# A change to a kernel

A Trainium2 kernel in raw Bass. Each change is traced through the code before it is run; then its result is given, and at the end why.

## The inputs

From the reference program:

~~~python
D_MODEL = 1024
BATCH = 1
SEQ = 1024
DEPTH = 1
N_META = 16
GRID_W = 64
HEAD_DIM = 64
N_Q_HEADS = 8
N_KV_HEADS = 2
GQA_GROUP = N_Q_HEADS // N_KV_HEADS
ATTN_WIDTH = N_Q_HEADS * HEAD_DIM
KV_WIDTH = N_KV_HEADS * HEAD_DIM
FOURIER_GROUPS = 8
FOURIER_GROUP_DIM = 64
FOURIER_WIDTH = FOURIER_GROUPS * FOURIER_GROUP_DIM
MIX_WIDTH = FOURIER_WIDTH + ATTN_WIDTH
IN_WIDTH = 2 * FOURIER_WIDTH + ATTN_WIDTH + 2 * KV_WIDTH + ATTN_WIDTH
SPLIT_POINTS = (FOURIER_WIDTH, 2 * FOURIER_WIDTH, 2 * FOURIER_WIDTH + ATTN_WIDTH,
                2 * FOURIER_WIDTH + ATTN_WIDTH + KV_WIDTH,
                2 * FOURIER_WIDTH + ATTN_WIDTH + 2 * KV_WIDTH)
Q_BLOCK = 128
ROPE_THETA = 10000.0
AXIS_ROT_DIM = HEAD_DIM // 2
AXIS_N_FREQ = AXIS_ROT_DIM // 2
EPS = 1e-6
PLE_DIM = 256
D_MIX = D_MODEL
RET_HEADS = 4
RET_HEAD_DIM = 128
RET_WIDTH = RET_HEADS * RET_HEAD_DIM
RET_CHUNK = 128
MLA_HEADS = 8
MLA_NOPE_DIM = 64
MLA_ROPE_DIM = 32
MLA_V_DIM = 64
MLA_Q_LORA = 384
def setup_inputs(seed=0):
    out = dict(first_inputs(seed))
    for name, value in second_inputs(seed + 1).items():
        if name != "x":
            out[name + "_2"] = value
    return out
def setup_inputs(seed=0):
    import zlib
    import numpy as np
    out = dict(_drawn_inputs(seed))
    spreads = {}
    factors = {'b_fmix': 3.725,
     'q_norm_g': 8.0,
     'k_norm_g': 8.0,
     'mla_q_norm_2': 7.703,
     'mla_kv_norm_2': 5.123,
     'ple_norm_2': 3.581,
     'b_ple_gate_2': 8.0,
     'ret_gn_w_2': 8.0}
    for name, (base, spread) in spreads.items():
        noise = np.random.default_rng([zlib.crc32(name.encode()), seed]).standard_normal(out[name].shape)
        drawn = base * np.exp(spread * noise) if base else spread * noise
        out[name] = __import__('jax').numpy.asarray(drawn.astype(out[name].dtype))
    for name, factor in factors.items():
        out[name] = (out[name] * factor).astype(out[name].dtype)
    return out
~~~

## The kernel

This version passes the check below. Parts that the changes do not touch are left out, as marked.

~~~python
from contextlib import ExitStack
import numpy as np
import concourse.bass as bass
from concourse import mybir
F32 = mybir.dt.float32
F32R = mybir.dt.float32r
BF16 = mybir.dt.bfloat16
I32 = mybir.dt.int32
ALU = mybir.AluOpType
ACT = mybir.ActivationFunctionType
AX = mybir.AxisListType
P = 128
T = 1024
META = 16
L = T + META
# ... lines 16 to 20 left out
NL = L // 2
# ... lines 22 to 29 left out
HALF = 512
# ... lines 31 to 33 left out
    at = len(LOADS)
# ... lines 35 to 60 left out
        self.sem, self.step, self.value, self.at, self.counted = sem, step, 0, {}, False
    def up(self, *names):
        self.value += self.step
        for n in names:
            assert not self.counted or self.at[n] == self.value, n
            self.at[n] = self.value
        return self.sem, self.step
    def on(self, name):
        return self.sem, self.at[name] if self.counted else self.at.get(name, self.step)
    def now(self):
        return self.sem, self.value
class Counting:
    def then_inc(self, sem, by):
        return self
    def wait_ge(self, sem, value):
        return self
# ... lines 77 to 79 left out
    tensor_copy = tensor_reduce = reciprocal = memset = dma_start = op
def two_block_kernel(nc, xT, pT, pos, slabs, cols, squares, rope1, dft, wf, cd, outT):
    with ExitStack() as ctx:
        base = 16512
        top = 207 * 1024
        def at(name, shape, dt, kb):
            size = int(np.prod(shape[1:])) * (2 if dt == BF16 else 4)
            assert int(kb * 1024) + size <= top, (name, kb, size)
            return nc.alloc_sbuf_tensor_at(name, shape, dt, offset=base + int(kb * 1024))
# ... lines 89 to 98 left out
        TINY = at("tiny", [P, 64], F32, 26.5)
        ONE = at("one", [P, 1], F32, 26.75)
# ... lines 101 to 103 left out
        XH = at("xh", [P, KT, L], F32R, 27)
        XL = at("xl", [P, KT, L], F32R, 59.5)
        X = at("x", [P, KT, L], F32, 92)
        FT = at("ft", [P, 4, 1042], F32, 92)
        K1 = at("k1", [P, L], F32, 112.75)
        V1 = at("v1", [P, L + META], F32, 117)
        Q1 = at("q1", [P, 4, T], F32, 121.25)
        TMP = [at(f"tmp{j}", [P, L], F32, 137.5 + 4.125 * j) for j in range(5)]
        COS1 = at("cos1", [P, L], F32, 158.25)
        SIN1 = at("sin1", [P, L], F32, 162.5)
        GT = at("gt", [P, KT, T], F32, 166.75)
        RS = at("rs", [P, L], F32, 199)
# ... lines 116 to 123 left out
        WBD = at("wbd", [P, 2, 4, P], F32, 158)
        GA = at("ga", [P, MT5, 512], F32, 27)
        GB = at("gb", [P, MT5, 512], F32, 37)
        QSB = at("qsb", [P, NL], F32, 203.5)
        PSB = at("psb", [P, NL], F32, 162.5)
        PTH = [at(f"pth{j}", [P, 8, HALF], F32R, (27, 68.25)[j]) for j in range(2)]
        PTL = [at(f"ptl{j}", [P, 8, HALF], F32R, (43, 84.25)[j]) for j in range(2)]
        PM = [at(f"pm{j}", [P, 4, META], F32, 205.75 + 0.25 * j) for j in range(2)]
# ... lines 132 to 137 stand in the diff
        QST = [at(f"qst{j}", [P, T], F32R, (199, 101.25)[j]) for j in range(2)]
        PB = [at(f"pb{j}", [P, T], F32, (154.75, 158.75, 112.75, 116.75)[j]) for j in range(4)]
        SMC = at("smc", [P, 2, 4 * META], F32, 203)
        OT = [at(f"ot{j}", [P, HALF], F32, 162.75 + 2 * j) for j in range(2)]
# ... lines 142 to 226 left out
        PS = [ctx.enter_context(nc.psum_tensor(f"ps{n}", [P, 2, HALF], F32)) for n in "abcd"]
        A, B, C, Dp = range(4)
        MUL, ADD, SUB, MAX = ALU.mult, ALU.add, ALU.subtract, ALU.max
        psum = signal("psum_written")
        acted = signal("act_written")
        vec = signal("dve_written")
        pooled = signal("pool_written")
# ... lines 234 to 243 left out
        def load(e, name, dst, src):
            e.dma_start(dst, src).then_inc(*landed[name].up("all"))
# ... lines 246 to 256 left out
        def pieces(p, m):
            (a, _, _), (b, _, _), (c, _, _) = thirds(p, m)
            return [(0, 352, a), (352, 352, b), (704, T - 704, c[:, 0:T - 704]), (T, META, c[:, T - 704:L - 704])]
# ... lines 260 to 264 left out
        def project(e, s, blocks, xh, xl, outs, name, hi=None, lo=None, m=P, used=True, between=None, total=None, n=0):
# ... lines 266 to 268 left out
            for blk, kt in blocks:
# ... lines 270 to 272 left out
                for pas, (lw, xx) in enumerate(((wh, xh), (wh, xl), (wl, xh))):
# ... lines 274 to 277 left out
                    for o, c0, cn in outs:
                        t = e.matmul(o, lhsT=lw, rhs=xx(kt, c0, cn), start=n == 0, stop=n == total - 1,
                                     skip_group_check=True)
# ... lines 281 to 283 left out
        def split(e, s):
# ... lines 285 to 288 left out
            e.tensor_tensor(WH[j][:, :], RAW[:, j, :], ONE[:, 0:1].to_broadcast([P, 1024]), MUL
# ... lines 290 to 306 left out
        def token_sums(e, pair, tile, rhs, w, name, meta=False, bank=0, first=True, last=True):
            n = 9 if meta else 8
            for c in range(n):
                rows = P if c < 8 else META
                t = e.matmul(PS[pair][0:rows, bank, c * w:c * w + w], lhsT=tile[:, c * P:c * P + rows], rhs=rhs,
                             start=first and c == 0, stop=last, skip_group_check=True)
            t.then_inc(*psum.up(name))
        def token_root(e, pair, n, w, name, meta=False, off=0, bank=0):
            o = 18 * off
            t = e.activation(TOK[:, o:o + 8 * w], PS[pair][:, bank, 0:8 * w], ACT.Sqrt, scale=1.0 / n, bias=col("eps"))
            if meta:
                m = slice(o + 8 * w, o + 9 * w)
                t = e.activation(TOK[0:META, m], PS[pair][0:META, 0, 8 * w:9 * w], ACT.Sqrt, scale=1.0 / n,
                                 bias=col("eps", 0, 0, META))
            t.then_inc(*acted.up(name))
        def token_reciprocal(e, w, name, meta=False, off=0):
            o = 18 * off
            t = e.reciprocal(TOK[:, o:o + 8 * w], TOK[:, o:o + 8 * w])
            if meta:
                m = slice(o + 8 * w, o + 9 * w)
                t = e.reciprocal(TOK[0:META, m], TOK[0:META, m])
            t.then_inc(*vec.up(name))
        def repeat(e, src, w, rb, name, meta=False):
            t = e.activation(rb.rearrange("p (c n) -> p c n", n=P // w),
                             src[:, 0:8 * w].unsqueeze(2).to_broadcast([P, 8 * w, P // w]), ACT.Copy)
            if meta:
                t = e.activation(RBM[0:META, :].rearrange("p (c n) -> p c n", n=P // w),
                                 src[0:META, 8 * w:9 * w].unsqueeze(2).to_broadcast([META, w, P // w]), ACT.Copy)
            t.then_inc(*acted.up(name))
        def spread(e, pair, rb, name, meta=None):
            for c in range(8):
                t = e.transpose(PS[pair][:, c // 4, (c % 4) * P:(c % 4) * P + P], rb[:, c * P:c * P + P], SQC[:, 0, :])
            if meta is not None:
                t = e.transpose(PS[meta][:, 0, 0:META], RBM[0:META, :], SQC[0:META, 0, 0:META])
            t.then_inc(*psum.up(name))
        def place_all(e, pair, src, name, meta=None):
# ... lines 343 to 361 left out
        def half_reciprocal(e, dst, h, name):
            e.reciprocal(mine4(dst, h), mine4(dst, h)).then_inc(*vec.up(name))
# ... lines 364 to 378 left out
        def act_norm1(e):
# ... lines 380 to 382 left out
            e.wait_ge(*landed["cols"].on("all"))
            e.activation(TINY[:, 0:1], col("eps"), ACT.Sqrt).then_inc(*acted.up("root table"))
            for kt in range(KT):
                e.wait_ge(*landed[f"x{kt}"].on("all"))
                if kt >= 5:
                    e.wait_ge(*vec.on(("x sum", kt - 4)))
                e.activation(x_square(kt), X[:, kt, :], ACT.Square).then_inc(*acted.up(("x sq", kt)))
# ... lines 390 to 403 left out
        def pe_norm1(e):
            e.wait_ge(*vec.on(("x sum", KT - 1)))
            e.wait_ge(*landed["squares"].on("all"))
# ... lines 407 to 409 left out
        def dve_norm1(e):
            fg = COLS[:, COL["final_g"]:COL["final_g"] + 8]
            e.wait_ge(*landed["cols"].on("all"))
            e.tensor_tensor(GSQ[:, :], fg, fg, MUL)
            e.tensor_tensor(GG, fg, COLS[:, COL["pre_mix"]:COL["pre_mix"] + 8], MUL).then_inc(*vec.up("gains"))
            for kt in range(1, KT):
# ... lines 416 to 418 left out
                e.tensor_tensor(TMP[4][:, :], TMP[4][:, :], x_square(kt), ADD).then_inc(*vec.up(("x sum", kt)))
# ... lines 420 to 434 left out
        def pool_norm1(e):
            e.memset(ONE[:, :], 1.0).then_inc(*pooled.up("one"))
            e.wait_ge(*pooled.on("one"))
# ... lines 438 to 440 left out
        def dve_f_in(e):
            x_ready(e)
            e.memset(FT[:, :, L:L + 2], 0.0).then_inc(*vec.up("ft zero"))
            for j in range(4):
                e.wait_ge(*psum.on(("f_in", j)))
                for c, n, o in pieces(*((A, C), (B, Dp))[j % 2]):
                    c = c + META if c < T else 0
# ... lines 448 to 451 left out
        def pe_f_in(e):
            e.wait_ge(*acted.on("x rs"))
            e.wait_ge(*split_done(S_IN1 + 1))
            for kt in range(KT):
                e.wait_ge(*acted.on(("x high", kt)))
                for pas in range(3):
                    if pas == 1:
                        e.wait_ge(*x_low(kt))
                    for j in range(2):
                        w = (WL if pas == 2 else WH)[j][:, kt * P:kt * P + P]
                        x = (XL if pas == 1 else XH)[:, kt, :]
                        for o, c0, cn in thirds(*((A, C), (B, Dp))[j]):
                            t = e.matmul(o, lhsT=w, rhs=x[:, c0:c0 + cn], start=kt == 0 and pas == 0,
                                         stop=kt == KT - 1 and pas == 2, skip_group_check=True)
# ... lines 466 to 473 left out
        def act_head_in(e, j):
# ... lines 475 to 487 left out
            w = L if j == 0 else T
# ... lines 489 to 507 left out
        def dve_turn(e, j):
            w, g = (L, "k_g") if j == 0 else (T, "q_g")
            t1 = turned_in(j)
            e.wait_ge(*acted.on(("head in", j)))
            if j == 0:
                e.wait_ge(*landed["cos1"].on("all"))
                e.wait_ge(*landed["sin1"].on("all"))
# ... lines 515 to 524 left out
            e.tensor_tensor(t1[:, 0:w], t1[:, 0:w], t2[:, 0:w], ADD).then_inc(*vec.up(("sum turned", j)))
# ... lines 526 to 528 left out
        def dve_head_out(e, j):
# ... lines 530 to 532 left out
            if j == 0:
                e.tensor_tensor(K1[:, T:L], t1[:, T:L], PS[Dp][:, 0, 0:META], MUL)
# ... lines 535 to 554 left out
        def act_heads(e):
# ... lines 556 to 559 left out
            t = e.activation(V1[:, L:L + META], o, ACT.Copy)
# ... lines 561 to 587 left out
        def act_gate(e, m):
# ... lines 589 to 595 left out
            e.activation(GTH[m % 2][:, :], both((A, B)[m % 2]), ACT.Tanh, scale=0.5).then_inc(*acted.up(("gate", m)))
        def dve_gate(e, m):
            e.wait_ge(*acted.on(("gate", m)))
            e.scalar_tensor_tensor(out=GT[:, m, :], in0=GTH[m % 2][:, :], scalar=1.0, in1=both((A, B)[m % 2]),
                                   op0=ADD, op1=MUL).then_inc(*vec.up(("gate", m)))
        def pe_mixes(e):
            e.wait_ge(*vec.on(("heads", 4)))
            e.wait_ge(*landed["wf"].on("all"))
            e.wait_ge(*landed["cd"].on("all"))
            for a in range(2):
                t = e.matmul(PS[C][:, a, :], lhsT=CD[:, a, :], rhs=WF[:, :], start=True, stop=True,
                             skip_group_check=True)
# ... lines 608 to 613 left out
        def dve_fold(e):
            e.wait_ge(*vec.on(("heads", 4)))
            e.tensor_tensor(FE[:, :, 0:NM], FT[:, :, 0:NM], FT[:, :, L:L - NM:-1], ADD)
            e.tensor_tensor(FO[:, :, 0:NM], FT[:, :, 0:NM], FT[:, :, L:L - NM:-1], SUB).then_inc(*vec.up("ft folded"))
# ... lines 618 to 628 left out
            return (A, B, C, Dp)[mt % 4]
        def four_pair(n):
            return (B, A)[n % 2] if n < 6 else (C, Dp)[n - 6]
        def fourier_free(e, n):
# ... lines 633 to 639 stand in the diff
            e.wait_ge(*vec.on(("gate", 7)))
            e.wait_ge(*vec.on("wbd"))
            for mt in range(MT5):
                w = min(P, NM - mt * P)
# ... lines 644 to 646 left out
                for a, F_ in enumerate((FE, FO)):
                    for ct in range(4):
                        t = e.matmul(PS[p][0:w, a, ct * P:ct * P + P], lhsT=F_[:, ct, mt * P:mt * P + w],
                                     rhs=WBD[:, a, ct, :], start=True, stop=True, skip_group_check=True)
                t.then_inc(*psum.up(("mixed", mt)))
            e.wait_ge(*acted.on(("mixed", MT5 - 1)))
            e.wait_ge(*landed["ct"].on("all"))
            e.wait_ge(*landed["st"].on("all"))
            for n in range(8):
# ... lines 656 to 666 left out
                c0, cn = h * (NL // 2), NL // 2
                for a, (G_, TB) in enumerate(((GA, CT), (GB, ST))):
                    for mt in range(MT5):
                        w = min(P, NM - mt * P)
                        t = e.matmul(PS[p][:, a, 0:cn], lhsT=G_[0:w, mt, dt * P:dt * P + P],
                                     rhs=TB[0:w, mt, c0:c0 + cn], start=mt == 0, stop=mt == MT5 - 1,
                                     skip_group_check=True)
                t.then_inc(*psum.up(("four", n)))
        def act_fourier(e):
# ... lines 676 to 681 left out
            for kv in range(2):
                mine, rest = slice(64 * kv, 64 * kv + 64), slice(64 - 64 * kv, 128 - 64 * kv)
                if kv == 0:
                    e.wait_ge(*vec.on(("heads", 0)))
                e.activation(KHH[kv][mine, :], K1[mine, :], ACT.Copy).then_inc(*acted.up(("k high", kv)))
                e.activation(KHH[kv][rest, :], K1[mine, :], ACT.Copy).then_inc(*acted.up(("k both", kv)))
# ... lines 688 to 699 left out
        def dve_fourier(e):
            for kv in range(2):
                mine, rest = slice(64 * kv, 64 * kv + 64), slice(64 - 64 * kv, 128 - 64 * kv)
                e.wait_ge(*acted.on(("k high", kv)))
                e.tensor_tensor(KLL[kv][mine, :], K1[mine, :], KHH[kv][mine, :], SUB)
                e.tensor_tensor(KLL[kv][rest, :], K1[mine, :], KHH[kv][mine, :], SUB).then_inc(*vec.up(("k low", kv)))
            dve_stage_first(e)
            for n in range(7):
                dve_four(e, n)
# ... lines 709 to 715 stand in the diff
            p = PS[four_pair(n)]
            k0 = META - 1 if h == 0 else 0
            k1 = cn if h == 0 else cn - 1
            e.wait_ge(*acted.on(("four", n)))
            e.scalar_tensor_tensor(out=PSB[:, 0:cn], in0=p[:, 0, 0:cn], scalar=col("b_fmix", dt), in1=QSB[:, 0:cn],
                                   op0=ADD, op1=SUB).then_inc(*vec.up(("four minus", n)))
            r0 = c0 + 1 + k0 - META
# ... lines 723 to 725 left out
            e.scalar_tensor_tensor(out=PSB[:, cn:2 * cn], in0=p[:, 0, 0:cn], scalar=col("b_fmix", dt),
                                   in1=QSB[:, 0:cn], op0=ADD, op1=ADD).then_inc(*vec.up(("four", n)))
            seg = GT[:, dt, T - (c0 + k1):T - (c0 + 1) + 1]
# ... lines 729 to 731 left out
        NU, NG = 64, 16
        LAG, AHEAD = 3, 7
        MXM, NB, RSA, RSM, RI = (TINY[:, 4 * n:4 * n + 4] for n in range(1, 6))
        MXT = TINY[:, 24:32]
        scale1 = HD ** -0.5
        v_both = [PS[C][:, :, :].rearrange("p a (k c) -> p (a k) c", c=P)[:, :, 64 * kv:64 * kv + 64] for kv in range(2)]
        v_meta = [PS[Dp][0:2 * META, 0, 64 * kv:64 * kv + 64] for kv in range(2)]
        def pe_values_in(e):
            for kt in range(8):
                e.transpose(PS[C][:, kt // 4, (kt % 4) * P:(kt % 4) * P + P], V1[:, kt * P:kt * P + P], SQC[:, 0, :])
            e.transpose(PS[Dp][0:2 * META, 0, 0:P], V1[:, T:L + META], SQC[:, 0, :]).then_inc(*psum.up("v turned"))
        def act_values_in(e):
            e.wait_ge(*psum.on("v turned"))
            for kv in range(2):
                e.activation(VS1[kv][:, 0:8, 0:64], v_both[kv], ACT.Copy)
                e.activation(VS1[kv][0:2 * META, 8, 0:64], v_meta[kv], ACT.Copy).then_inc(*acted.up(("v high", kv)))
        def dve_values_in(e):
            e.wait_ge(*acted.on(("v high", 1)))
            for kv in range(2):
                e.tensor_tensor(VS1[kv][:, 0:8, 64:128], v_both[kv], VS1[kv][:, 0:8, 0:64], SUB)
                t = e.tensor_tensor(VS1[kv][0:2 * META, 8, 64:128], v_meta[kv], VS1[kv][0:2 * META, 8, 0:64], SUB)
            t.then_inc(*vec.up("v low"))
        def dve_stage_first(e):
            e.tensor_scalar(QST[0][0:64, :], Q1[0:64, 0, :], 1.0, None, MUL).then_inc(*vec.up(("q high", 0)))
            e.wait_ge(*vec.on(("q high", 0)))
            e.tensor_tensor(QST[0][64:128, :], Q1[0:64, 0, :], QST[0][0:64, :], SUB).then_inc(*vec.up(("q", 0)))
        def pool_stage_high(e, n):
            tile, s = divmod(n, 2)
            mine = slice(64 * s, 64 * s + 64)
# ... lines 761 to 764 left out
            e.tensor_tensor(QST[s][mine, :], Q1[mine, tile, :], ONE[mine, 0:1].to_broadcast([64, T]), MUL
                            ).then_inc(*pooled.up(("q high", n)))
            e.wait_ge(*pooled.now())
        def pool_stage_low(e, n):
            tile, s = divmod(n, 2)
            mine, rest = slice(64 * s, 64 * s + 64), slice(64 - 64 * s, 128 - 64 * s)
            e.wait_ge(*pooled.now())
            e.tensor_tensor(QST[s][rest, :], Q1[mine, tile, :], QST[s][mine, :], SUB).then_inc(*pooled.up(("q", n)))
            e.wait_ge(*pooled.now())
        def staged(n):
            return (pooled if n else vec).on(("q", n))
        def pe_meta_scores(e, g):
            s = (g // 2) % 2
            e.wait_ge(*staged(g // 2))
# ... lines 779 to 791 stand in the diff
            s, qt = (u // 8) % 2, u % 8
            q = QST[s][:, qt * P:qt * P + P]
            if qt == 0:
                e.wait_ge(*staged(u // 8))
            if u >= 2:
                e.wait_ge(*acted.on(("exp", u - 2)))
            for h in range(2):
                c = slice(h * HALF, h * HALF + HALF)
                e.matmul(PS[u % 2][:, h, :], lhsT=q, rhs=KHH[s][:, c], start=True, stop=False, skip_group_check=True)
                t = e.matmul(PS[u % 2][:, h, :], lhsT=q, rhs=KLL[s][:, c], start=False, stop=True,
                             skip_group_check=True)
            t.then_inc(*psum.up(("s", u)))
        def pe_turns(e, u):
            e.wait_ge(*pooled.on(("p", u)))
            for h in range(2):
                if u >= 1:
                    e.wait_ge(*vec.on(("p low", u - 1, h)))
                for kt in range(4):
                    c = (4 * h + kt) * P
                    t = e.transpose(PS[C][:, h, kt * P:kt * P + P], PB[u % 4][:, c:c + P], SQC[:, 0, :])
# ... lines 812 to 818 stand in the diff
        def pe_values(e, g, third):
            s = (g // 2) % 2
            for n in range(6 * third, min(6 * third + 6, 17)):
                kt, hl = divmod(n, 2)
                rows = slice(0, P) if kt < 8 else slice(0, 2 * META)
# ... lines 824 to 830 left out
                t = e.matmul(PS[Dp][:, 1, :], lhsT=VS1[s][rows, kt, :], rhs=rh, start=n == 0, stop=n == 16,
                             skip_group_check=True)
# ... lines 833 to 847 left out
        def act_exps(e, u):
            v, g = u % 4, u // 4
            e.wait_ge(*vec.on(("bias", u)))
            if u >= 4:
                e.wait_ge(*psum.on(("turned", u - 4, 1)))
            e.activation(PB[v][:, :], both(u % 2), ACT.Exp, scale=scale1, bias=NB[:, v:v + 1],
                         accum_out=RSA[:, v:v + 1]).then_inc(*acted.up(("exp", u)))
            if v == 0 and g >= 2:
# ... lines 856 to 861 stand in the diff
                e.wait_ge(*psum.on(("turned", u, h)))
                if v == 0 and h == 0 and g >= 2:
                    e.wait_ge(*psum.on(("out", g - 2)))
# ... lines 865 to 875 stand in the diff
                if 0 <= u - LAG < NU:
                    act_parts(e, u - LAG)
                if u < NU:
                    act_exps(e, u)
                if u == 0:
                    act_four(e, 7)
                if g >= 0 and phase == 1:
# ... lines 883 to 885 left out
                    e.activation(PMT[:, :], PS[Dp][0:2 * META, 0, :], ACT.Copy).then_inc(*acted.up(("meta turned", g)))
                if g == NG - 1 and phase < 3:
                    act_first_half(e, phase)
                if g >= 0 and phase == 3:
                    s = (g // 2) % 2
                    mine, rest = slice(64 * s, 64 * s + 64), slice(64 - 64 * s, 128 - 64 * s)
# ... lines 892 to 908 stand in the diff
            e.tensor_reduce(MXM[:, v:v + 1], both(u % 2), AX.X, MAX).then_inc(*vec.up(("max", u)))
            e.wait_ge(*vec.on(("max", u)))
            e.tensor_scalar(NB[:, v:v + 1], MXM[:, v:v + 1], MXT[:, 4 * (g % 2) + v:4 * (g % 2) + v + 1], -scale1,
# ... lines 912 to 922 stand in the diff
                e.wait_ge(*acted.on(("p high", u, h)))
                e.tensor_tensor(PTL[g % 2][:, 4 * h:4 * h + 4, v * P:v * P + P],
                                PS[C][:, h, :].rearrange("p (k q) -> p k q", q=P),
                                PTH[g % 2][:, 4 * h:4 * h + 4, v * P:v * P + P], SUB
                                ).then_inc(*vec.up(("p low", u, h)))
        def dve_outputs(e, g):
# ... lines 929 to 936 stand in the diff
                if u < NU:
                    dve_maxima(e, u)
                if 0 < u - 1 < NU:
                    dve_norms(e, u - 1)
                if u == 0:
                    dve_norms(e, 0)
                    dve_four(e, 7)
# ... lines 944 to 950 stand in the diff
            e.wait_ge(*vec.on("v low"))
            for u in range(NU + AHEAD + 1):
# ... lines 953 to 961 stand in the diff
                    pool_stage_high(e, u // 8 + 1)
                if u < NU and u % 8 == 3 and u < NU - 8:
                    pool_stage_low(e, u // 8 + 1)
                if u >= AHEAD + 4 and (u - AHEAD) % 4 == 0:
                    pool_gate(e, (u - AHEAD) // 4 - 1)
# ... lines 967 to 973 stand in the diff
            e.wait_ge(*pooled.on(("meta high", g)))
            e.tensor_tensor(PMS[g % 2][:, :, META:2 * META], PM[g % 2][:, :, :], hi, SUB
                            ).then_inc(*pooled.up(("meta parts", g)))
        def pool_gate(e, g):
            tile, s, c0 = g // 4, (g // 2) % 2, (g % 2) * HALF
            mine = slice(64 * s, 64 * s + 64)
            seg = GT[mine, tile + 4, c0:c0 + HALF]
            e.wait_ge(*vec.on(("out", g)))
            e.wait_ge(*pooled.now())
            e.tensor_tensor(seg, OT[g % 2][mine, :], seg, MUL).then_inc(*pooled.up(("gated", g)))
# ... lines 984 to 1002 left out
        def dve_angles(e, inv, pi, ang, kround, red, name):
            e.tensor_scalar(ang, pi, col(inv), None, MUL).then_inc(*vec.up((name, 0)))
            e.wait_ge(*vec.on((name, 0)))
            e.tensor_scalar(kround, ang, 1.0 / TWO_PI, MAGIC, MUL, ADD).then_inc(*vec.up((name, 1)))
            e.wait_ge(*vec.on((name, 1)))
            e.tensor_scalar(kround, kround, MAGIC, None, SUB).then_inc(*vec.up((name, 2)))
            for n, c in enumerate((C1, C2, C3)):
                e.wait_ge(*vec.on((name, 2 + n)))
                e.scalar_tensor_tensor(out=red, in0=kround, scalar=-c, in1=ang if n == 0 else red, op0=MUL, op1=ADD
                                       ).then_inc(*vec.up((name, 3 + n)))
        def dve_angles_end(e, red, name):
            e.wait_ge(*vec.on((name, 5)))
            e.tensor_scalar(red, red, PI_LO, -PI_LO, ALU.min, MAX).then_inc(*vec.up((name, "red")))
        def act_table(e, CO, SI, ang, red, name):
# ... lines 1017 to 1020 left out
            e.activation(CO[:, :], ang, ACT.Sin, scale=-1.0, bias=col("halfpi")).then_inc(*acted.up((name, "cos")))
# ... lines 1022 to 1052 left out
        def act_out1(e):
            act_split_half(e, GT, 1, "mix1", range(KT - 1))
            e.wait_ge(*pooled.on(("gated", NG - 1)))
# ... lines 1056 to 1077 left out
        def sync_residual(e):
            e.wait_ge(*psum.on(("out", NG - 1)))
# ... lines 1080 to 1086 left out
        def act_h_roots(e, h):
# ... lines 1088 to 1090 left out
            e.activation(mine4(R12, h), mine4(R12, h), ACT.Sqrt, scale=1.0 / D, bias=col("eps")
# ... lines 1092 to 1098 left out
        def dve_out1(e):
            e.wait_ge(*psum.on(("out", NG - 1)))
            dve_split_half(e, GT, 0, "mix1", (0, 1))
            dve_outputs(e, NG - 1)
            dve_split_half(e, GT, 0, "mix1", range(2, KT))
            dve_split_half(e, GT, 1, "mix1")
            for n in range(16):
                h, m = divmod(n, 8)
                e.wait_ge(*psum.on(("out1", n)))
                e.wait_ge(*landed[f"h{m}"].on("all"))
                e.tensor_tensor(half(H[:, m, :], h), half(H[:, m, :], h), quarter(n), ADD).then_inc(*vec.up(("h1", n)))
                if n < 15:
                    dve_split(e, S_OUT1 + n + 2)
                if n == 2:
                    e.wait_ge(*landed["pos"].on("all"))
# ... lines 1114 to 1134 left out
                else:
                    e.wait_ge(*vec.on(("acc1", n - 1)))
                    e.tensor_tensor(half(ACC1, h), half(ACC1, h), half(RS1, n % 2), ADD)
                    e.scalar_tensor_tensor(out=half(ACC2, h), in0=half(RS1, n % 2), scalar=GSQ[:, m:m + 1],
                                           in1=half(ACC2, h), op0=MUL, op1=ADD).then_inc(*vec.up(("acc1", n)))
# ... lines 1140 to 1150 left out
        def dve_h_roots(e, h):
            r1, r12 = mine4(R1, h), mine4(R12, h)
            e.wait_ge(*acted.on(("r1 root", h)))
            e.reciprocal(r1, r1).then_inc(*vec.up(("r1", h)))
# ... lines 1155 to 1159 left out
            e.reciprocal(r12, r12).then_inc(*vec.up(("r12 over", h)))
            e.wait_ge(*vec.on(("r12 over", h)))
# ... lines 1162 to 1186 left out
        def pe_retention(e, h):
# ... lines 1188 to 1215 left out
            for n in range(NCH - 1):
                t = e.matmul(place(C, n), lhsT=RKN[:, n, :], rhs=RVN[:, n, :], start=True, stop=True,
                             skip_group_check=True)
            t.then_inc(*psum.up(("ret u", h)))
            e.wait_ge(*vec.on(("rq", h)))
            for n in range(NCH):
                t = e.matmul(place(Dp, n), lhsT=chunk(RK, n), rhs=chunk(RQ, n), start=True, stop=True,
                             skip_group_check=True)
# ... lines 1224 to 1231 left out
            for n in range(NCH):
                e.matmul(place(A, n), lhsT=RVN[:, n, :], rhs=chunk(RT1, n), start=n % 4 == 0, stop=False,
                         skip_group_check=True)
            e.wait_ge(*vec.on(("states", h)))
            for n in range(NCH):
                t = e.matmul(place(A, n), lhsT=chunk(RV, n), rhs=chunk(RRAW, n), start=False, stop=True,
                             skip_group_check=True)
# ... lines 1239 to 1244 left out
        def act_retention(e, h):
# ... lines 1246 to 1270 left out
            if h == 0:
                for m in range(KT):
                    e.wait_ge(*landed[f"spill{m}"].on("all"))
            else:
                e.wait_ge(*vec.on(("rg", h - 1)))
            e.activation(RTH[:, :], both(B), ACT.Tanh, scale=0.5).then_inc(*acted.up(("rg", h)))
# ... lines 1277 to 1284 left out
        def act_keys_in(e, h):
            e.wait_ge(*psum.on(("rk", h)))
            e.activation(RRAW[:, :], both(A), ACT.Copy, scale=ret_scale).then_inc(*acted.up(("rk in", h)))
# ... lines 1288 to 1303 left out
        def dve_turn2(e, dst, h, name):
# ... lines 1305 to 1309 left out
            e.tensor_tensor(dst[:, :], dst[:, :], RT1[:, :], ADD).then_inc(*vec.up((name, h)))
        def dve_retention(e, h):
# ... lines 1312 to 1336 left out
            if h == 0:
                e.wait_ge(*landed["rx"].on("all"))
# ... lines 1339 to 1356 left out
            if h in (1, 2):
                e.wait_ge(*acted.on(("lora", h)))
                e.tensor_tensor(LSQ[:, :], LSQ[:, :], RTH[:, :], ADD).then_inc(*vec.up("q sq two" if h == 1 else "q sq sum"))
# ... lines 1360 to 1362 left out
            if h == 1:
                e.wait_ge(*landed["pos2"].on("all"))
# ... lines 1365 to 1445 left out
        def dve_latents(e):
            e.wait_ge(*acted.on(("lora", 4)))
            e.tensor_tensor(LSQ[:, :], LSQ[:, :], RTH[:, :], ADD).then_inc(*vec.up("kv sq sum"))
# ... lines 1449 to 1455 left out
            e.wait_ge(*landed["mask"].on("all"))
# ... lines 1457 to 1463 left out
            e.tensor_tensor(KRR[64:96, :], KRR[64:96, :], LSQ[64:96, :], ADD).then_inc(*vec.up("kr"))
# ... lines 1465 to 1555 left out
        def pe_mla_scores(e, U):
# ... lines 1557 to 1571 left out
            for b in range((n + HALF - 1) // HALF):
# ... lines 1573 to 1577 left out
                t = e.matmul(o, lhsT=QL[:, q0:q0 + P], rhs=KH[:, c], start=False, stop=not diag,
                             skip_group_check=True)
# ... lines 1580 to 1585 left out
        def dve_mla_maxima(e, U):
            v, n = U % 4, U % 8 * P + P
            e.wait_ge(*psum.on(("ms", U)))
            e.tensor_reduce(MXM[:, v:v + 1], both(U % 2)[:, 0:n], AX.X, MAX).then_inc(*vec.up(("mmax", U)))
            e.wait_ge(*vec.on(("mmax", U)))
            e.tensor_scalar(NB[:, v:v + 1], MXM[:, v:v + 1], -scale2, None, MUL).then_inc(*vec.up(("mbias", U)))
        def act_mla_exps(e, U):
# ... lines 1593 to 1597 left out
            e.activation(LPB[u][:, 0:n], both(U % 2)[:, 0:n], ACT.Exp, scale=scale2, bias=NB[:, v:v + 1],
                         accum_out=RSA[:, v:v + 1]).then_inc(*acted.up(("mexp", U)))
        def dve_mla_norms(e, U):
            v = U % 4
            e.wait_ge(*acted.on(("mexp", U)))
            e.reciprocal(RI[:, v:v + 1], RSA[:, v:v + 1]).then_inc(*vec.up(("mone over", U)))
        def pool_mla_norms(e, U):
            v, n = U % 4, U % 8 * P + P
            e.wait_ge(*vec.on(("mone over", U)))
# ... lines 1607 to 1639 left out
        def pe_mla_out(e, U):
# ... lines 1641 to 1647 left out
            for kt in range(nk):
                c0 = max(0, kt - 4 * g) * P
# ... lines 1650 to 1653 left out
        def act_mla_out(e, U):
            h = U // 8
            mine, rest = slice(64 * (h % 2), 64 * (h % 2) + 64), slice(64 - 64 * (h % 2), 128 - 64 * (h % 2))
# ... lines 1657 to 1659 left out
            e.activation(MOT[mine, :], PS[Dp][rest, 1, :], ACT.Copy).then_inc(*acted.up(("mout", U)))
        def dve_mla_out(e, U):
            h, g = U // 8, U % 8 // 4
            mine = slice(64 * (h % 2), 64 * (h % 2) + 64)
# ... lines 1664 to 1862 left out
        def act_n3(e, m, h):
            e.wait_ge(*vec.on(("h2", m, h)))
            x = half(H[:, m, :], h)
            e.activation(half(MH[:, m, :], h), x, ACT.Copy, scale=col("pre_ffn", m)).then_inc(*acted.up(("n3 high", m, h)))
# ... lines 1867 to 1872 left out
        def dve_out2(e):
            dve_split_half(e, MX, 0, "mix2", LATE)
            dve_split_half(e, MX, 1, "mix2", EARLY + LATE)
            for n in range(16):
                h, m = divmod(n, 8)
                e.wait_ge(*acted.on(("o2 sq", n)))
                if m:
                    if m >= 2:
                        e.wait_ge(*vec.on(("acc3", n - 1)))
                    e.tensor_tensor(half(ACC3, h), half(ACC3, h), half(RS2, n % 2), ADD).then_inc(*vec.up(("acc3", n)))
# ... lines 1883 to 1904 left out
        def dve_h2(e, m, h):
# ... lines 1906 to 1909 left out
            e.wait_ge(*landed[f"h2{m}"].on("all"))
            e.wait_ge(*vec.on(("o2 normed", m, h)))
            e.tensor_tensor(x, x, o, ADD).then_inc(*vec.up(("h2", m, h)))
# ... lines 1913 to 1925 left out
        def dve_pair(e, m, h):
            e.wait_ge(*acted.on(("h2 sq", m + 1, h)))
            e.tensor_tensor(SQ8[:, m, :], SQ8[:, m, :], SQ8[:, m + 1, :], ADD).then_inc(*vec.up(("h2 pair", m, h)))
# ... lines 1929 to 1998 left out
                e.tensor_tensor(WRF[n % NW][:, :], x, y, WEIGHTS[product(n)][2]).then_inc(*pooled.up(("sum", n)))
        def act_high(e, n):
# ... lines 2001 to 2010 left out
            e.activation(WRH[n % NW][:, :], x, ACT.Copy).then_inc(*acted.up(("high part", n)))
        def pool_low(e, n):
            e.wait_ge(*acted.on(("high part", n)))
            x = WRF[n % NW][:, :] if summed(n) else weight_blocks(n)[0]
            e.tensor_tensor(WRL[n % NW][:, :], x, WRH[n % NW][:, :], SUB).then_inc(*pooled.up(("low", n)))
        def dve_low(e, n):
            e.wait_ge(*acted.on(("high part", n)))
            x = WRF[n % NW][:, :] if summed(n) else weight_blocks(n)[0]
            e.tensor_tensor(WRL[n % NW][:, :], x, WRH[n % NW][:, :], SUB).then_inc(*vec.up(("low", n)))
# ... lines 2020 to 2039 left out
        def act_scaled_input(e, m):
            e.wait_ge(*landed[f"spill2{m}"].on("all"))
            e.wait_ge(*vec.on(("n3 low", m, 1)))
            e.activation(H[:, m, :], H[:, m, :], ACT.Copy, scale=col("pre_ffn", m)).then_inc(*acted.up(("x", m)))
# ... lines 2044 to 2095 left out
        def pe_up_unit(e, n):
# ... lines 2097 to 2112 left out
            for kt in range(4):
                high, low, _ = x_product(p, kt)
                for pas, (wt, x) in enumerate(((WRH, high), (WRH, low), (WRL, high))):
                    t = e.matmul(o, lhsT=wt[n % NW][:, kt * P:kt * P + P], rhs=x,
                                 start=kt == 0 and pas == 0 and p not in (7, 6), stop=kt == 3 and pas == 2,
                                 skip_group_check=True)
# ... lines 2119 to 2157 left out
        def act_tanh(e, c, m):
# ... lines 2159 to 2161 left out
            e.activation(TH[:, :], HF[c % 2][m][:, :], ACT.Tanh, scale=0.5).then_inc(*acted.up(("tanh", c, m)))
# ... lines 2163 to 2178 left out
        def dve_half_sums(e, c):
            for m in range(2):
# ... lines 2181 to 2184 left out
                e.tensor_tensor(half_sum(c, m), half(f, 0), half(f, 1), ADD).then_inc(*vec.up(("half sum", c, m)))
# ... lines 2186 to 2207 left out
        def wait_hidden(e, i):
            p, kt = UNITS[NUP + i]
            for jl in DOWN_TOKENS[p][:2]:
                x = [lo <= kt < hi for lo, hi in PIECES[jl]].index(True)
                e.wait_ge(*landed[f"b{jl}{x}"].on("all"))
# ... lines 2213 to 2253 left out
        def pe_down_unit(e, i):
# ... lines 2255 to 2259 left out
            for m in range(4):
# ... lines 2261 to 2268 left out
                for pas, (wt, x) in enumerate(((WRH[n % NW], BH), (WRH[n % NW], BL), (WRL[n % NW], BH))):
                    t = e.matmul(down_bank(q, m), lhsT=wt[:, m * P:m * P + P], rhs=x[slot(i)][:, :],
                                 start=kt == 0 and pas == 0 and p != 7, stop=kt == NKT - 1 and pas == 2,
                                 skip_group_check=True)
# ... lines 2273 to 2291 left out
                e.tensor_scalar(fa(1, 1, m), x, -1.0, None, MUL).then_inc(*vec.up(("sum", 0, m)))
# ... lines 2293 to 2465 left out
        def dve_f_sum(e, h, x):
# ... lines 2467 to 2469 left out
            e.tensor_tensor(half(FSUM, h), half(FSUM, h), FSQ[x % 2][:, :], ADD).then_inc(*vec.up(("f sum", h, x)))
        def act_end_early(e, i):
            if i == 4 * NKT + 2:
                e.wait_ge(*vec.on(("b low", 4 * NKT - 1)))
                for m in range(KT):
                    e.wait_ge(*landed[f"spill2{m}"].on("all"))
# ... lines 2476 to 2482 left out
            if i in (6 * NKT + 5, 6 * NKT + 6):
                kt = i - 6 * NKT - 5
                e.wait_ge(*landed["p"].on("all"))
# ... lines 2486 to 2537 left out
        def act_end(e):
# ... lines 2539 to 2557 left out
            for n in range(16):
# ... lines 2559 to 2570 left out
                if m >= 4:
                    e.wait_ge(*vec.on(("out", "all", m - 4, h)))
# ... lines 2573 to 2579 left out
        def sync_store(e, n):
            m, h = 4 * (n // 8) + 2 * (n // 4 % 2) + n % 2, n // 2 % 2
            e.wait_ge(*vec.on(("out", "all", m, h)))
# ... lines 2583 to 2592 left out
        def dve_h3(e, m, h):
            if m < KT:
# ... lines 2595 to 2598 left out
                e.wait_ge(*landed[f"he{h}"].on("all"))
                e.wait_ge(*vec.on(("f normed", m, h)))
                e.tensor_tensor(x, x, f, ADD).then_inc(*vec.up(("h3", m, h)))
# ... lines 2602 to 2607 left out
        def dve_end(e):
# ... lines 2609 to 2629 left out
            e.reciprocal(R4, R4).then_inc(*vec.up("e rstd"))
            e.wait_ge(*psum.on("e spread"))
            for n in range(16):
# ... lines 2633 to 2647 left out
                e.scalar_tensor_tensor(out=x, in0=o, scalar=0.5, in1=x, op0=MUL, op1=ADD
                                       ).then_inc(*vec.up(("out", "all", m, h)))
# ... lines 2650 to 2652 left out
        def dve_f_rstd(e, h):
            e.wait_ge(*acted.on(("f root", h)))
            half_reciprocal(e, R2, h, ("f over", h))
            e.wait_ge(*vec.on(("f over", h)))
            e.tensor_tensor(mine4(R2, h), mine4(R2, h), mine4(R3, h), MUL).then_inc(*vec.up(("f rstd", h)))
        def pool_end(e):
            for m in range(1, 8):
# ... lines 2660 to 2662 left out
                e.tensor_tensor(ESUM[:, :], ESUM[:, :], E2[m % 2][:, :], ADD).then_inc(*pooled.up(("e sum", m)))
# ... lines 2664 to 2797 left out
    vec = {"zeta": zeta, "gch": gch, "inv_ret": inv_ret[:, None], "inv_mla": inv_mla[:, None],
           "sgn_ret": half[:, None], "sgn_mla": sgn_mla[:, None], "eps": np.full((P, 1), EPS),
           "halfpi": np.full((P, 1), np.pi / 2)}
# ... lines 2801 to 2845 left out
    sq, rope1, dft, cd, vec = shape_constants()
# ... lines 2847 to 2872 left out
~~~

## The check

Each version is built for the chip and then run in the instruction-level simulator with its race detector on. The run must end, and the outputs must be finite and agree with the reference within bounds. A version can fail by a data race, a semaphore race, a deadlock, NaN or inf, wrong values, a read of memory that it has not written, or a refusal by the build. The simulator fills memory that was never written with NaN and refuses most reads of bytes that still belong to an earlier tile.

## Change 1, to the kernel above

~~~diff
--- before.py
+++ after.py
@@ -132,6 +132,7 @@
         KHH = [at(f"khh{j}", [P, L], F32R, 137.5 + 8.25 * j) for j in range(2)]
         KLL = [at(f"kll{j}", [P, L], F32R, 141.625 + 8.25 * j) for j in range(2)]
         PMS = [at(f"pms{j}", [P, 4, 2 * META], F32R, (206.25, 203.5)[j]) for j in range(2)]
+        KMETA = [at(f"kmeta{j}", [P, 2, 1056], F32R, 137.5 + 8.25 * j) for j in range(2)]
         PMX = [at(f"pmx{j}", [P, 4, 2 * META], F32, (206.25, 203.5)[j]) for j in range(2)]
         PMT = at("pmt", [2 * META, HALF], F32R, 108.5)
         VS1 = [at(f"vs1{j}", [P, 9, P], F32R, 59 + 4.625 * j) for j in range(2)]
@@ -633,7 +634,7 @@
             if n == 6:
                 e.wait_ge(*vec.on("v low"))
             elif n == 7:
-                e.wait_ge(*acted.on(("meta s", 0)))
+                e.wait_ge(*vec.on(("meta s", 0)))
             elif n >= 2:
                 e.wait_ge(*vec.on(("four", n - 2)))
         def pe_fourier(e):
@@ -709,7 +710,7 @@
                 if n == 1:
                     dve_values_in(e)
                 if n == 4:
-                    dve_meta_max(e, 0)
+                    dve_meta_scores(e, 0)
         def dve_four(e, n):
             dt, h = divmod(n, 2)
             c0, cn = h * (NL // 2), NL // 2
@@ -779,13 +780,11 @@
             if g >= 3:
                 e.wait_ge(*acted.on(("meta turned", g - 3)))
             elif g >= 1:
-                e.wait_ge(*acted.on(("meta s", g - 1)))
+                e.wait_ge(*vec.on(("meta s", g - 1)))
             for v in range(4):
                 c0 = (4 * (g % 2) + v) * P
-                o = PS[Dp][:, 0, v * META:v * META + META]
-                e.matmul(o, lhsT=QST[s][:, c0:c0 + P], rhs=KHH[s][:, T:L], start=True, stop=False,
-                         skip_group_check=True)
-                t = e.matmul(o, lhsT=QST[s][:, c0:c0 + P], rhs=KLL[s][:, T:L], start=False, stop=True,
+                t = e.matmul(PS[Dp][:, 0, 2 * v * META:2 * v * META + 2 * META].rearrange("p (a b) -> p a b", b=META),
+                             lhsT=QST[s][:, c0:c0 + P], rhs=KMETA[s][:, :, T:L], start=True, stop=True,
                              skip_group_check=True)
             t.then_inc(*psum.up(("meta s", g)))
         def pe_scores(e, u):
@@ -812,7 +811,7 @@
                 t.then_inc(*psum.up(("turned", u, h)))
         def pe_meta_turn(e, g):
             e.wait_ge(*pooled.on(("meta parts", g)))
-            e.wait_ge(*acted.on(("meta s", min(g + 2, NG - 1))))
+            e.wait_ge(*vec.on(("meta s", min(g + 2, NG - 1))))
             for x in range(4):
                 t = e.transpose(PS[Dp][0:2 * META, 0, x * P:x * P + P], PMX[g % 2][:, x, :], SQC[:, 0, :])
             t.then_inc(*psum.up(("meta turned", g)))
@@ -856,6 +855,9 @@
                 e.wait_ge(*pooled.on(("meta parts", g - 2)))
             e.activation(PM[g % 2][:, v, :], SMC[:, g % 2, v * META:v * META + META], ACT.Exp, scale=scale1,
                          bias=NB[:, v:v + 1], accum_out=RSM[:, v:v + 1]).then_inc(*acted.up(("exps", u)))
+            e.wait_ge(*acted.on(("exps", u)))
+            e.activation(RSA[:, v:v + 1], RSA[:, v:v + 1], ACT.Identity, bias=RSM[:, v:v + 1]
+                         ).then_inc(*acted.up(("all sum", u)))
         def act_parts(e, u):
             v, g = u % 4, u // 4
             for h in range(2):
@@ -865,11 +867,15 @@
                 e.activation(PTH[g % 2][:, 4 * h:4 * h + 4, v * P:v * P + P],
                              PS[C][:, h, :].rearrange("p (k q) -> p k q", q=P), ACT.Copy
                              ).then_inc(*acted.up(("p high", u, h)))
+        def meta_product(part):
+            return PS[Dp][:, 0, 0:8 * META].rearrange("p (v a b) -> p v a b", a=2, b=META)[:, :, part, :]
+        def meta_scores(g):
+            return SMC[:, g % 2, :].rearrange("p (a b) -> p a b", b=META)
         def act_meta_scores(e, g):
             e.wait_ge(*psum.on(("meta s", g)))
             if g >= 2:
                 e.wait_ge(*vec.on(("meta max", g - 2)))
-            e.activation(SMC[:, g % 2, :], PS[Dp][:, 0, 0:4 * META], ACT.Copy).then_inc(*acted.up(("meta s", g)))
+            e.activation(meta_scores(g), meta_product(0), ACT.Copy).then_inc(*acted.up(("meta s high", g)))
         def act_attention(e):
             for u in range(NU + AHEAD):
                 g, phase = divmod(u - AHEAD, 4)
@@ -892,17 +898,18 @@
                     e.wait_ge(*psum.on(("out", g)))
                     if g >= 2:
                         e.wait_ge(*pooled.on(("gated", g - 2)))
-                    e.activation(OT[g % 2][mine, :], PS[Dp][rest, 1, :], ACT.Copy).then_inc(*acted.up(("out low", g)))
+                    e.activation(OT[g % 2][mine, :], PS[Dp][rest, 1, :], ACT.Copy, scale=0.5).then_inc(*acted.up(("out low", g)))
                 if u % 4 == 2 and u < NU - 4:
                     act_meta_scores(e, u // 4 + 1)
         def act_first_half(e, x):
             e.wait_ge(*psum.on(("out", NG - 2)))
             e.wait_ge(*pooled.on(("gated", NG - 2 if x == 2 else NG - 5)))
             act_split_half(e, GT, 0, "mix1", range(3 * x, min(3 * x + 3, KT)))
-        def dve_meta_max(e, g):
-            e.wait_ge(*acted.on(("meta s", g)))
-            e.tensor_reduce(MXT[:, 4 * (g % 2):4 * (g % 2) + 4], SMC[:, g % 2, :].rearrange("p (a b) -> p a b", b=META),
-                            AX.X, MAX).then_inc(*vec.up(("meta max", g)))
+        def dve_meta_scores(e, g):
+            e.wait_ge(*acted.on(("meta s high", g)))
+            e.tensor_tensor(meta_scores(g), meta_scores(g), meta_product(1), ADD).then_inc(*vec.up(("meta s", g)))
+            e.wait_ge(*vec.on(("meta s", g)))
+            e.tensor_reduce(MXT[:, 4 * (g % 2):4 * (g % 2) + 4], meta_scores(g), AX.X, MAX).then_inc(*vec.up(("meta max", g)))
         def dve_maxima(e, u):
             v, g = u % 4, u // 4
             e.wait_ge(*psum.on(("s", u)))
@@ -912,11 +919,8 @@
                             MAX, MUL).then_inc(*vec.up(("bias", u)))
         def dve_norms(e, u):
             v = u % 4
-            e.wait_ge(*acted.on(("exps", u)))
-            e.tensor_scalar(RI[:, v:v + 1], RSA[:, v:v + 1], RSM[:, v:v + 1], 2.0, ADD, MUL
-                            ).then_inc(*vec.up(("all sum", u)))
-            e.wait_ge(*vec.on(("all sum", u)))
-            e.reciprocal(RI[:, v:v + 1], RI[:, v:v + 1]).then_inc(*vec.up(("one over", u)))
+            e.wait_ge(*acted.on(("all sum", u)))
+            e.reciprocal(RI[:, v:v + 1], RSA[:, v:v + 1]).then_inc(*vec.up(("one over", u)))
         def dve_parts(e, u):
             v, g = u % 4, u // 4
             for h in range(2):
@@ -929,8 +933,8 @@
             s = (g // 2) % 2
             mine = slice(64 * s, 64 * s + 64)
             e.wait_ge(*acted.on(("out low", g)))
-            e.tensor_tensor(OT[g % 2][mine, :], OT[g % 2][mine, :], PS[Dp][mine, 1, :], ADD
-                            ).then_inc(*vec.up(("out", g)))
+            e.scalar_tensor_tensor(out=OT[g % 2][mine, :], in0=PS[Dp][mine, 1, :], scalar=0.5, in1=OT[g % 2][mine, :],
+                                   op0=MUL, op1=ADD).then_inc(*vec.up(("out", g)))
         def dve_attention(e):
             for u in range(NU + AHEAD):
                 g, phase = divmod(u - AHEAD, 4)
@@ -944,7 +948,7 @@
                 if g >= 1 and phase == 0:
                     dve_outputs(e, g - 1)
                 if u % 4 == 3 and u < NU - 4:
-                    dve_meta_max(e, u // 4 + 1)
+                    dve_meta_scores(e, u // 4 + 1)
                 if 0 <= u - LAG < NU:
                     dve_parts(e, u - LAG)
         def pool_attention(e):
@@ -953,9 +957,10 @@
                 v, g = u % 4, u // 4
                 if u < NU:
                     e.wait_ge(*vec.on(("one over", u)))
-                    e.tensor_tensor(PB[v][:, :], PB[v][:, :], RI[:, v:v + 1].to_broadcast([P, T]), MUL)
+                    e.tensor_tensor(PB[v][:, :], PB[v][:, :], RI[:, v:v + 1].to_broadcast([P, T]), MUL
+                                    ).then_inc(*pooled.up(("p", u)))
                     e.tensor_tensor(PM[g % 2][:, v, :], PM[g % 2][:, v, :], RI[:, v:v + 1].to_broadcast([P, META]), MUL
-                                    ).then_inc(*pooled.up(("p", u)))
+                                    ).then_inc(*pooled.up(("meta p", u)))
                 if u < NU and v == 3:
                     pool_meta_parts(e, g)
                 if u < NU and u % 8 == 1 and u < NU - 8:
@@ -967,7 +972,7 @@
         def pool_meta_parts(e, g):
             if g >= 2:
                 e.wait_ge(*psum.on(("meta turned", g - 2)))
-            e.wait_ge(*pooled.on(("p", 4 * g + 3)))
+            e.wait_ge(*pooled.on(("meta p", 4 * g + 3)))
             hi = PMS[g % 2][:, :, 0:META]
             e.tensor_tensor(hi, PM[g % 2][:, :, :], ONE[:, 0:1].unsqueeze(2).to_broadcast([P, 4, META]), MUL
                             ).then_inc(*pooled.up(("meta high", g)))
~~~

### Trace

1. Hunks in order.
- `KMETA[j]`: new F32R [128, 2, 1056] at 137.5 + 8.25j KiB, over KHH[j] and KLL[j].
- `fourier_free` n==7: the wait moves from `acted` to `vec` ("meta s", 0).
- `dve_fourier` n==4: calls `dve_meta_scores(e, 0)`.
- `pe_meta_scores`: wait on `vec`; one matmul per v, rhs `KMETA[s][:, :, T:L]`, into Dp bank 0, columns 32v..32v+32.
- `pe_meta_turn`: wait on `vec` ("meta s", min(g+2, 15)).
- `act_exps`: new wait ("exps", u) and an Identity, RSA = RSA + RSM, signalling acted ("all sum", u).
- `meta_product`, `meta_scores` views; ACT copies part 0 to SMC, signalling ("meta s high", g).
- "out low" copy gets scale 0.5.
- `dve_meta_scores`: adds part 1 from PSUM into SMC, then the max.
- `dve_norms`: waits ("all sum", u), RI = 1/RSA, factor 2 dropped.
- `dve_outputs`: OT = 0.5·PS + OT.
- `dve_attention`: renamed call.
- Pool: ("p", u) moves to the PB multiply; PM multiply signals ("meta p", u); `pool_meta_parts` waits on it.

2. KMETA bytes. Row of 1056 × 4 = 4224 B = 4.125 KiB. Half 0 starts at 137.5 + 8.25j = KHH[j]; half 1 at 141.625 + 8.25j = KLL[j]. Columns 1024:1040 lie inside the 1040 written columns, so the padding 1040:1056 is untouched. End for j=1: 154 KiB, below PB[0] at 154.75. Addresses match.

3. Who writes those bytes under the name `kmeta`? Nobody: the writes are `e.activation(KHH[kv][mine, :], ...)`, `KHH[kv][rest, :]` and the two `e.tensor_tensor(KLL[kv]...)`. The check refuses "bytes that still belong to an earlier tile". Here the bytes belong to khh/kll, written last, and are read through a tensor never written. Is such a read refused? The printed pair PMS/PMX is the same form: `PMS[g % 2]` is written in `pool_meta_parts` and `e.transpose(..., PMX[g % 2][:, x, :], ...)` reads the same addresses (206.25, 203.5) under another name that no printed line writes. These are raw fixed-address tensors, not pool tiles with a release, and that read returns the data written at the address. The bytes for KMETA hold exactly the intended, freshly written keys. The question narrows to ordering and to shape: KMETA's row is 2112 elements while KHH's is 1040, but each partition starts at the same offset, so partition p maps to partition p. Whether the simulator treats a differently shaped alias alike is not shown; this stays a residual risk.

4. Ordering of that read. The old matmuls read KHH[s][:, T:L] and KLL[s][:, T:L] at the same point. For g=0, `staged(0)` is vec ("q", 0), raised in `dve_stage_first` after both ("k low", kv) on the same in-order DVE queue. ("k low") waits only on ("k high", kv); the wait for ("k both") lies in lines left out (656–666) and served the same bytes before. Same bytes, same moment.

5. PSUM output. v=0: columns 0..32; v=3: 96..128, all in Dp bank 0, 128 fp32. Each has start=True, stop=True. The Trainium skill, "PSUM — Partial Sum Buffer", states that a first matmul clears bits, not data, so the earlier v outputs stay readable. Layout (v, a, b) matches `meta_product`'s "p (v a b)". High + low equals the former accumulated sum. The moving pattern is [128, 2, 16] with step 1056 within the row of 2112; moving size 32, even.

6. Dp bank 0 users include meta scores (PE), ACT copy, new DVE read, meta turn (PE), ACT copy to PMT. ACT read → DVE read: `e.wait_ge(*acted.on(("meta s high", g)))`. DVE read g → PE scores g+1: for g+1 = 1, 2 directly by vec ("meta s", g). For g ≥ 3 the wait is ("meta turned", g−3) from ACT, which follows psum ("meta turned", g−3), which waits vec ("meta s", g−1). For g=3: turn 0 waits ("meta s", 2). Closed. Turn g for g=13..15 waits ("meta s", 15). Can the PMT copy of turn g overlap DVE's read for g+3? Scores g+3 wait on that copy's signal, and the DVE read follows the scores. Fourier n=7 writes Dp after vec ("meta s", 0). Scores 1 against `dve_four(e, 7)`: same position as before, lines left out. Bank 1 is separate.

7. Deadlock? DVE signals ("meta s", g) at u = 4g−1, after ACT's copy at u = 4g−2. Turn g feeds ACT at u−7 = 4g+1, u = 4g+8, and needs ("meta s", g+2) from DVE u = 4g+7. At that u DVE first runs `dve_maxima(4g+7)`, `dve_norms(4g+6)`; these need scores 4g+7 and ACT u=4g+6, not the turn, provided PE issues scores 4g+7 before turn g. The PE loop is left out. If PE issues the turn at its u = 4g+7 (phase 0) before scores 4g+7, a cycle would form; formerly the wait was on ACT u = 4g+6 only. In `dve_attention` maxima precede the lagged work, suggesting scores first, but the order is unseen. For g=0 in Fourier: DVE n==4 calls it at the place where ("meta s", 0) of ACT was already awaited, and n=7 on PE waits afterwards.

8. RSA. Identity at u reads RSA[v], RSM[v] after ("exps", u), which follows ("exp", u) on the same counter. DVE reads RSA after ("all sum", u). Overwrite at u+4 waits vec ("bias", u+4), raised in DVE iteration u+4, after `dve_norms(u)` in iteration u+1. RSM rewrite at u+4 on ACT: covered through DVE, which waited ("all sum", u) before ("bias", u+4). RI[v] rewrite at u+4 against Pool's reads at u: ("all sum", u+4) follows ACT's wait ("turned", u, 1), which follows ("p", u). That now covers the PB multiply only, not the PM multiply that also reads `RI[:, v]`.

9. Follow that gap. PM multiply u reads RI[v] and signals ("meta p", u). DVE writes RI[v] in `dve_norms(u+4)`, iteration u+5. Earlier, in iteration u+4, `dve_parts(u+1)` waits ("p high", u+1, h), which follows ("turned", u+1), which waits pooled ("p", u+1). On the counter, ("p", u+1) is raised after ("meta p", u), so the value includes it; each Q7 core takes its own partitions in FIFO order, so completion of the later implies the earlier. Closed. PM reuse: ACT waits ("meta parts", g−2), which follows ("meta p", 4(g−2)+3).

10. SMC. ACT write for g waits ("meta max", g−2); DVE's add reads and writes after ACT's signal; the reduce waits ("meta s", g). ACT's meta exp reads SMC after ("bias", u), later than the add on DVE. The add for g at u=4g−1 follows ACT's copy, itself behind ACT's reads for g−2. One PSUM input per DVE op; legal.

11. Scale. Old RI = 1/(2·sum); new RI = 1/sum, with 0.5 on both output halves: 0.5·low + 0.5·high. Identical result. In the new scalar_tensor_tensor the only SBUF tensor input starts at `mine`.

12. Weighing. No fault follows from the printed lines. The riskiest new access is the read of `KMETA[s][:, :, T:L]` under an unwritten name, closed by the byte match in step 2 and the wait `staged(g // 2)`; next comes the later ("meta s") signal against the unseen PE order. The forecast is a pass, with moderate confidence.

Verdict before the run: it passes the check (chance of passing: 66 in 100).

### Result

The version read memory that it had not written, or went out of bounds.

~~~text
RuntimeError: Attempt to read data for sbuf tensor kmeta0_102 (id: 60) accessed memory that's potentially conflicting with
  - khh0_96 (line 88, 
~~~

## Trying a fix

The message refuses a read of `kmeta0_102` (id 60), because the memory potentially conflicts with `khh0_96`; line 88 belongs to khh0, and the text is cut there. `KMETA[0]` starts at 137.5 KiB and spans 8.25 KiB, over `KHH[0]` and `KLL[0]`. ACT and DVE write the keys through those two names, and nothing writes `kmeta`. `pe_meta_scores` then reads `KMETA[s][:, :, T:L]`, which the change added. Correct addresses and ordering do not make the tensor the owner of the bytes. `PMS` and `PMX` also share bytes, and the unchanged kernel passes with them. A repair must give writers and reader one tensor. Making KHH and KLL views of KMETA does this at the allocation, also serves unseen users of those names, and keeps the single matmul.

~~~diff
--- before.py
+++ after.py
@@ -130,8 +130,8 @@
         PTL = [at(f"ptl{j}", [P, 8, HALF], F32R, (43, 84.25)[j]) for j in range(2)]
         PM = [at(f"pm{j}", [P, 4, META], F32, 205.75 + 0.25 * j) for j in range(2)]
-        KHH = [at(f"khh{j}", [P, L], F32R, 137.5 + 8.25 * j) for j in range(2)]
-        KLL = [at(f"kll{j}", [P, L], F32R, 141.625 + 8.25 * j) for j in range(2)]
+        KMETA = [at(f"kmeta{j}", [P, 2, 1056], F32R, 137.5 + 8.25 * j) for j in range(2)]
+        KHH = [KMETA[j][:, 0, 0:L] for j in range(2)]
+        KLL = [KMETA[j][:, 1, 0:L] for j in range(2)]
         PMS = [at(f"pms{j}", [P, 4, 2 * META], F32R, (206.25, 203.5)[j]) for j in range(2)]
-        KMETA = [at(f"kmeta{j}", [P, 2, 1056], F32R, 137.5 + 8.25 * j) for j in range(2)]
         PMX = [at(f"pmx{j}", [P, 4, 2 * META], F32, (206.25, 203.5)[j]) for j in range(2)]
         PMT = at("pmt", [2 * META, HALF], F32R, 108.5)
~~~

The writes through KHH and KLL now land in the tensor that the meta matmul reads, at unchanged addresses: 1056 elements of 4 bytes make 4224 bytes, the old distance between the two halves. Each view keeps 1040 columns, so the copies from K1 match. New risks are a left-out use that needs a tensor rather than a view, and a conflict with TMP over the wider allocation. The unseen PE order against the later `meta s` signal also remains. A pass is likely. Chance of passing: 80 in 100.

The patched version passed the check.

The run bears out that `KMETA` was refused over its name: with `KHH` and `KLL` as views, writers and reader share one tensor and the check passes (the patched version was not run on a chip). The patch only quiets the check: addresses, instructions and waits stay as they were. It gives up nothing of the change and keeps the single matmul. The pass does not show by what rule PMS and PMX are accepted.

## Why change 1 failed

The message refuses a read under the name `kmeta0` of memory that potentially conflicts with `khh0`, the name under which the bytes were written. Not every read under a second name is refused, since the unchanged kernel reads through `PMX` what it wrote through `PMS` and passes. Before the change each printed key read of the scores went through the name that had written the key.

Only the checker objects. The Trainium skill, "SBUF — State Buffer", states that later dims step along the same partition, so a chip would fetch the intended key bytes (not run).

The trace in hindsight. Step 3 found the place: "Who writes those bytes under the name `kmeta`? Nobody". It then closed on an analogy: "The printed pair PMS/PMX is the same form". That was assumed: `PMX` is read by `e.transpose`, `KMETA[s]` by `e.matmul`, and the declarations differ. `PMS` and `PMX` are both [P, 4, 2 * META] at (206.25, 203.5), 512 B each, one exactly over the other. `KMETA[j]` is 8448 B laid over two separate 4160 B tensors. The message contradicts the claim that raw fixed-address tensors escape the ownership check, since `kmeta0` is such a tensor.

Step 3 kept this as "a residual risk", yet step 12 called the read "closed by the byte match in step 2 and the wait `staged(g // 2)`". Those settle address and order, not ownership.

The counts in steps 2, 5, 7 and 11 hold. The possible cycle of step 7 and the RI gap of steps 8 and 9 concern lines that the patched version keeps; neither was reported there.

To carry over. When a change adds a fixed-address tensor over existing ones and reads through it, look for a line that writes those bytes under that name first; where there is none, the check may refuse the read even though the address and the order are right. An existing alias that passes is no evidence for a new one while the rule that accepts it is not known.
